# A change to a kernel

A Trainium2 kernel in raw Bass. Each change is traced through the code before it is run; then its result is given, and at the end why.

## The inputs

From the reference program:

~~~python
D_MODEL = 2048
BATCH = 1
SEQ = 256
DEPTH = 2
ROPE_THETA = 10000.0
RMS_EPS = 1e-6
DIFF_SUBLN_EPS = 1e-5
A_HEAD_DIM = 128
A_HEADS = D_MODEL // 256
A_WIDTH = A_HEADS * A_HEAD_DIM
MOBA_BLOCK = 256
MOBA_TOPK = 3
MOBA_Q_CHUNK = 64
B_HEAD_DIM = 128
B_HEADS = D_MODEL // 512
B_WIDTH = 2 * B_HEADS * B_HEAD_DIM
DENSE_Q_BLOCK = 128
EVEN_IN = 3 * A_WIDTH + 3 * B_WIDTH
EVEN_OUT = A_WIDTH + B_WIDTH
C_HEAD_DIM = 64
C_Q_HEADS = D_MODEL // C_HEAD_DIM
C_KV_HEADS = C_Q_HEADS // 8
C_WINDOW = 128
C_Q_WIDTH = C_Q_HEADS * C_HEAD_DIM
C_KV_WIDTH = C_KV_HEADS * C_HEAD_DIM
ODD_IN = C_Q_WIDTH + 2 * C_KV_WIDTH
FFN_HIDDEN = -(-8 * D_MODEL // (3 * 256)) * 256
N_EVEN = (DEPTH + 1) // 2
N_ODD = DEPTH // 2
N_MOD = 6
kernel_name = "hybrid_moba_diff_swa_adaln_trunk"
_drawn_inputs = setup_inputs
def setup_inputs(seed: int = 0) -> dict:
    key = jax.random.key(seed)
    ks = jax.random.split(key, 17)
    def nrm(k, shape, s):
        return jax.random.normal(k, shape, jnp.float32) * s
    return {
        "x": nrm(ks[0], (BATCH, SEQ, D_MODEL), 1.0),
        "c": nrm(ks[1], (BATCH, D_MODEL), 1.0),
        "ada_w": nrm(ks[2], (DEPTH, D_MODEL, N_MOD * D_MODEL), 0.5 * D_MODEL ** -0.5),
        "ada_b": nrm(ks[3], (DEPTH, N_MOD * D_MODEL), 0.02),
        "ab_w_in": nrm(ks[4], (N_EVEN, D_MODEL, EVEN_IN), D_MODEL ** -0.5),
        "ab_w_out": nrm(ks[5], (N_EVEN, EVEN_OUT, D_MODEL), EVEN_OUT ** -0.5),
        "diff_lambda": nrm(ks[6], (N_EVEN, 4, B_HEAD_DIM), 0.1),
        "diff_subln": 1.0 + nrm(ks[7], (N_EVEN, 2 * B_HEAD_DIM), 0.02),
        "swa_w_in": nrm(ks[8], (N_ODD, D_MODEL, ODD_IN), D_MODEL ** -0.5),
        "swa_b_in": nrm(ks[9], (N_ODD, ODD_IN), 0.02),
        "swa_w_out": nrm(ks[10], (N_ODD, C_Q_WIDTH, D_MODEL), C_Q_WIDTH ** -0.5),
        "swa_b_out": nrm(ks[11], (N_ODD, D_MODEL), 0.02),
        "swa_sinks": nrm(ks[12], (N_ODD, C_Q_HEADS), 0.5),
        "ffn_w_in": nrm(ks[13], (DEPTH, D_MODEL, 2 * FFN_HIDDEN), D_MODEL ** -0.5),
        "ffn_w_out": nrm(ks[14], (DEPTH, FFN_HIDDEN, D_MODEL), FFN_HIDDEN ** -0.5),
        "final_norm": 1.0 + nrm(ks[15], (D_MODEL,), 0.02),
    }
def setup_inputs(seed=0):
    import zlib
    import numpy as np
    out = dict(_drawn_inputs(seed))
    spreads = {}
    factors = {'diff_subln': 8.0,
     'swa_b_in': 8.0,
     'swa_b_out': 8.0,
     'swa_sinks': 8.0,
     'final_norm': 2.741}
    for name, (base, spread) in spreads.items():
        noise = np.random.default_rng([zlib.crc32(name.encode()), seed]).standard_normal(out[name].shape)
        drawn = base * np.exp(spread * noise) if base else spread * noise
        out[name] = jnp.asarray(drawn.astype(out[name].dtype))
    for name, factor in factors.items():
        out[name] = (out[name] * factor).astype(out[name].dtype)
    return out
~~~

## The kernel

This version passes the check below. Parts that the changes do not touch are left out, as marked.

~~~python
from contextlib import ExitStack
import numpy as np
import concourse.bass as bass
from concourse import mybir
ALU = mybir.AluOpType
ACT = mybir.ActivationFunctionType
F32 = mybir.dt.float32
F32R = mybir.dt.float32r
BF16 = mybir.dt.bfloat16
AX_X = mybir.AxisListType.X
ds = bass.ds
P = 128
D = 2048
SEQ = 256
TT = SEQ // P
NT = 512
KT = D // P
NB = D // NT
# ... lines 19 to 22 left out
PAIRS = 4
# ... lines 24 to 28 left out
RMS_EPS = 1e-6
# ... lines 30 to 32 left out
USED_CREDIT = PAIRS
ADA_CREDIT = START_SLOTS
EVAC_CREDIT = 2
HT_CREDIT = 2
class Phase:
    def __init__(self, prev, n, blocks, pairs, ada, src=None, src0=0, evacs=None, lag=0):
        self.n, self.blocks, self.pairs, self.ada, self.lag = n, blocks, pairs, ada, lag
        self.evacs = blocks if evacs is None else evacs
        self.quads = blocks * pairs // 2
        self.src, self.src0 = src, src0
        self.quad0 = prev.quad0 + prev.n * prev.quads if prev else 0
        self.block0 = prev.block0 + prev.n * prev.evacs if prev else 0
# ... lines 45 to 49 left out
    def pair(self, i, p):
        return 2 * self.quad0 + i * (2 * self.quads) + p
# ... lines 52 to 61 left out
        last = max(u for u in range(self.quads) if u % RAW == t % RAW)
        return self.quads - last + t
    def used(self, i, b):
# ... lines 65 to 88 left out
C_PE = {0: "scores", 3: "pT01", 4: "pT23", 6: "out", 7: "yT"}
# ... lines 90 to 106 left out
def kernel_program(nc, T):
    chain = []
# ... lines 109 to 116 left out
    AB_OUT = phase(1, 4, 8, 7, src="ab_out", lag=7)
    FFN = []
    C_KV = C_Q = C_OUT = None
    for layer in range(2):
# ... lines 121 to 129 left out
        if layer == 0:
            C_KV = phase(1, 1, 8, 0, src="swa_in")
            C_Q = phase(4, 1, 8, 0, src="swa_in", src0=4)
            C_OUT = phase(1, 4, 8, 0, src="swa_out", evacs=8)
    assert chain[-1].ada0 == 96
    with ExitStack() as ctx:
        def sb(name, shape, dt=F32):
            return ctx.enter_context(nc.sbuf_tensor(name, shape, dt))
        def sem(name):
            return ctx.enter_context(nc.semaphore(name))
# ... lines 140 to 148 left out
        spare = sb("spare", [P, 2048])
        cond = sb("cond", [P, D])
        work = sb("work", [P, 4096])
        gate = sb("gate", [P, D])
        ident = sb("ident", [P, P])
        ident_b = sb("ident_b", [P, P], BF16)
        mask_own = sb("mask_own", [P, P], BF16)
        mask_prev = sb("mask_prev", [P, P], BF16)
# ... lines 157 to 162 left out
        ssq = sb("ssq", [P, 8])
        early_root = sb("early_root", [P, 2])
        squares = sb("squares", [P, TT, NB])
        rstd = sb("rstd", [P, 8])
# ... lines 167 to 173 left out
        ps = ctx.enter_context(nc.psum_tensor("ps", [P, 8 * 512], F32))
        def bank(b, n=1):
            return ps[:, b * 512:(b + n) * 512]
# ... lines 177 to 193 left out
        upd = work[:, 2048:3072].rearrange("p (t n) -> p t n", t=TT)
        bias_o = ada_raw[:, 0, 3, :]
        half_c = [ada_raw[:, 0, 1:3, :]] + [work[:, a:a + 1024].rearrange("p (t n) -> p t n", t=TT) for a in (2048, 3072, 0)]
        xn = work[:, :].rearrange("p (t n) -> p t n", t=TT)
# ... lines 198 to 202 left out
        squared = xT_lo[:, :, :].rearrange("p k s -> p (k s)").rearrange("p (t n) -> p t n", t=TT)
# ... lines 204 to 208 left out
        final_landed = sem("final_norm_landed")
# ... lines 210 to 215 left out
        pair_used = sem("pair_used")
        evacuated = sem("evacuated")
# ... lines 218 to 221 left out
        mods_ready = sem("mods_ready")
        ssq_done = sem("ssq_done")
        ms_done = sem("mean_square_done")
        root_done = sem("root_done")
# ... lines 226 to 231 stand in the diff
        xh_done = sem("xT_hi_done")
        xl_done = sem("xT_lo_done")
        x0T_done = sem("first_xT_done")
        x0m_done = sem("first_xT_modulated")
# ... lines 236 to 272 left out
        def _(sp):
            sp.dma_start(cond[:, :], T["c"].partition_broadcast(P)).then_inc(s_cond, 16)
            def ada(ph, i, a):
                q = ph.ada_tile(i, a)
                sp.wait_ge(ada_done, ADA_CREDIT + q - ADA_RAW + 1)
                sp.dma_start(ada_slot[a % ADA_RAW], T["ada"][q]).then_inc(ada_landed[a % ADA_RAW], 16)
            def start_tile(m):
                if m >= START_SLOTS:
                    sp.wait_ge(ada_done, ADA_CREDIT + m - START_SLOTS + 1)
                sp.dma_start(ada_slot[m % START_SLOTS], T["ada"][m]).then_inc(ada_landed[m % START_SLOTS], 16)
            def weights(ph, i, t):
                sp.wait_ge(lo_ready, LO_CREDIT + 2 * (ph.quad(i, t) - ph.raw_distance(t) + 1))
                sp.dma_start(raw[:, t % RAW, :, :].rearrange("p a n -> p (a n)"),
                             T[ph.src][ph.src0 + i * ph.quads + t]).then_inc(raw_landed[t % RAW], 16)
            def body(ph, i, first=False):
                for t in range(ph.quads):
                    weights(ph, i, t)
                    for a in ph.ada_after(t):
                        if ph is FFN[1][0][0] and first and a == 0:
                            sp.wait_ge(evacuated, EVAC_CREDIT + C_OUT.block0 + 5)
                        ada(ph, i, a)
            for j in range(8):
                start_tile(4 * j)
                start_tile(4 * j + 1)
                if j == 0:
                    for t in range(TT):
                        sp.dma_start(x[:, t, :], T["x"][:, t, :]).then_inc(x_landed[t], 16)
# ... lines 300 to 302 left out
                for t in range((3 * j + 1) // 2, (3 * j + 4) // 2):
                    if t == 3:
                        sp.wait_ge(s_setup, 1)
# ... lines 306 to 308 left out
            for n, ph in enumerate(chain):
                if ph is START or ph is AB0:
                    continue
                if chain[n - 1].quads % RAW:
                    sp.wait_ge(lo_ready, LO_CREDIT + 2 * ph.quad0)
# ... lines 314 to 320 stand in the diff
        @block.gpsimd
        def _(pool):
            pool.sem_inc(lo_ready, LO_CREDIT)
            pool.sem_inc(pair_used, USED_CREDIT)
            pool.sem_inc(ada_done, ADA_CREDIT)
            pool.sem_inc(evacuated, EVAC_CREDIT)
            pool.sem_inc(hidT_done, HT_CREDIT)
            pool.sem_inc(hTl_done, HT_CREDIT)
            for dst, name in ((ident[:, :], "ident"), (rope_ab[:, :, :, :], "rope_ab"), (rope_c[:, :, :, :], "rope_c"),
                              (ada_bias[:, :, :, :], "ada_bias"), (masks, "masks")):
                pool.dma_start(dst, T[name]).then_inc(s_const, 16)
            for dst, name in ((subln[:, :], "subln"), (sinks[:, :], "sinks"), (lam_rows, "lam")):
                pool.dma_start(dst, T[name].partition_broadcast(P)).then_inc(s_const, 16)
            for c in range(5):
                if c == 0:
                    pool.wait_ge(xT_done, 8)
                else:
                    pool.wait_ge(evacuated, EVAC_CREDIT + C_KV.block0 + c)
                pool.dma_start(bias_c, T["swa_b_in"][c].partition_broadcast(P)).then_inc(bias_landed, 16)
            for n in range(NB):
# ... lines 341 to 348 stand in the diff
                t = p // 2
                if p % 2 == 0:
                    act.wait_ge(raw_landed[t % RAW], 16 * ph.raw_fills(i, t))
# ... lines 352 to 369 stand in the diff
                    act.wait_ge(xT_done, 4 * (n - 1) + c + 1)
                    for k in range(2):
                        kt = 4 * c + k
                        o = ps[:, kt * SEQ:(kt + 1) * SEQ]
                        last = nc.scalar.activation(o, o, ACT.Identity, bias=shift[:, kt:kt + 1],
                                                    scale=scale[:, kt:kt + 1])
                    last.then_inc(mod_act, 1)
                def halve(c):
                    act.wait_ge(mod_act, 4 * (n - 1) + c + 1)
                    act.wait_ge(mod_dve, 4 * (n - 1) + c + 1)
                    nc.scalar.activation(xT_hi[:, 4 * c:4 * c + 4, :],
                                         bank(2 * c, 2).rearrange("p (k s) -> p k s", k=4), ACT.Copy).then_inc(xh_done, 1)
# ... lines 382 to 392 left out
            def copy_qT(u):
                act.wait_ge(qT_done, u + 1)
                nc.scalar.activation(qT, bank(4, 2).rearrange("p (h s) -> p h s", h=4), ACT.Copy).then_inc(qT_copied, 1)
            def copy_kT(u):
                act.wait_ge(kT_done, u + 1)
                nc.scalar.activation(kT, bank(6, 2).rearrange("p (h s) -> p h s", h=4), ACT.Copy).then_inc(kT_copied, 1)
            def copy_v(u):
                act.wait_ge(pair_used, UNIT[u][0].used(UNIT[u][1], 2) if u else USED_CREDIT + AB0.pair(0, 22))
                nc.scalar.activation(v_ab, bank(2 * (u % 2) if u else 2, 2).rearrange("p (t n) -> p t n", t=TT),
                                     ACT.Copy).then_inc(v_copied, 1)
            def exps(u, scale, pr, c=False):
# ... lines 404 to 406 left out
                for t in range(TT):
                    for h in range(4):
                        src = ps[:, 4 * 512 + 256 * h:4 * 512 + 256 * h + 256] if t else \
                            ps[:, 6 * 512 + 128 * h:6 * 512 + 128 * h + 128]
                        last = nc.scalar.activation(pr[:, h, 128 * t:128 + 256 * t], src, ACT.Exp,
                                                    bias=negtop[:, t, h:h + 1], scale=scale,
                                                    accum_out=den[:, t, h:h + 1])
                last.then_inc(probs_done, 1)
            def copy_pT(dst, done):
                act.wait_ge(pT_done, done)
                nc.scalar.activation(dst, bank(7)[:, 0:384], ACT.Copy).then_inc(pT_act, 1)
            def sub_norm(u):
# ... lines 419 to 427 left out
                nc.scalar.activation(rstd[:, 4:8], ssq[:, 4:8], ACT.Sqrt).then_inc(sub_root, 1)
            def y_hi(u, at, n, b):
                act.wait_ge(yT_done, u + 1)
                nc.scalar.activation(hT_hi[:, ds(at, n), :], ps[:, b * 512:b * 512 + n * SEQ].rearrange("p (k s) -> p k s", k=n),
                                     ACT.Copy).then_inc(yTh_done, 1)
            act.wait_ge(s_cond, 16)
            nc.scalar.activation(cond[:, :], cond[:, :], ACT.Silu).then_inc(s_silu_c, 1)
# ... lines 435 to 444 stand in the diff
                    last = nc.scalar.activation(xn[:, t, c * NT:(c + 1) * NT], x[:, t, c * NT:(c + 1) * NT], ACT.Copy,
                                                scale=rstd[:, t:t + 1])
                last.then_inc(xn_done, 1)
            normalise(0)
            for j in range(8):
# ... lines 450 to 454 left out
                for k in range(2):
                    kt = 2 * j + k
                    o = ps[:, (6 + j % 2) * 512 + k * SEQ:(6 + j % 2) * 512 + (k + 1) * SEQ]
                    last = nc.scalar.activation(o, o, ACT.Identity, bias=mod[:, 0, 0, kt:kt + 1],
                                                scale=mod[:, 0, 1, kt:kt + 1])
                last.then_inc(x0m_done, 1)
                act.wait_ge(x0m_done, j + 1)
                nc.scalar.activation(xT_hi[:, 2 * j:2 * j + 2, :], bank(6 + j % 2).rearrange("p (k s) -> p k s", k=2),
                                     ACT.Copy).then_inc(x0h_done, 1)
# ... lines 464 to 502 left out
            for n in range(32):
# ... lines 504 to 508 left out
                if n in (19, 21, 29):
                    j = (19, 21, 29).index(n)
                    square(j, EVAC_CREDIT + AB_OUT.block0 + j + 1)
            def root_table():
                nc.scalar.activation(early_root[:, :], ssq[:, 2:4], ACT.Sqrt)
            def to_norm(n, ph, nxt):
# ... lines 515 to 522 stand in the diff
                def silu_step(ph, h0, j, b):
                    blk = ph.block0 + j
                    act.wait_ge(pair_used, USED_CREDIT + 2 * ph.quad0 + 8 * (j + 1))
                    act.wait_ge(evacuated, blk + 1)
                    nc.scalar.activation(silu[:, b, :, :],
                                         bank(2 * b, 2).rearrange("p (t n) -> p t n", t=TT)[:, :, 0:HB],
                                         ACT.Silu).then_inc(silu_done, 1)
                def hidden_hi(h0, j, b):
                    act.wait_ge(hidT_done, HT_CREDIT + h0 + j + 1)
                    nc.scalar.activation(hT_hi[:, ds(2 * j, 2), :], bank(4 + b).rearrange("p (k s) -> p k s", k=2),
                                         ACT.Copy).then_inc(hTh_done, 1)
# ... lines 534 to 566 left out
            def c_stages(g):
# ... lines 568 to 578 left out
                if g == 11:
                    act.wait_ge(kT_done, 5)
                    nc.scalar.activation(kT_c[:, 0:4, :], bank(4, 2).rearrange("p (g s) -> p g s", g=4), ACT.Copy)
                    nc.scalar.activation(kT_c[:, 4:8, :], bank(6, 2).rearrange("p (g s) -> p g s", g=4),
                                         ACT.Copy).then_inc(kT_copied, 1)
                for c in range(4):
                    for half, at in ((0, 6), (1, 10)):
                        if g == 8 * (c + 1) + at:
                            act.wait_ge(qT_done, 5 + 2 * c + half)
                            nc.scalar.activation(qT[:, 2 * half:2 * half + 2, :],
                                                 bank(2).rearrange("p (h s) -> p h s", h=2), ACT.Copy).then_inc(qT_copied, 1)
# ... lines 590 to 593 left out
            for n in range(32):
                hi(C_OUT, 0, n)
                c_stages(32 + n)
                if n in (25, 29):
                    square((n - 25) // 4, EVAC_CREDIT + C_OUT.block0 + 5 + (n - 25) // 4)
            square(2, EVAC_CREDIT + C_OUT.block0 + 7)
# ... lines 600 to 607 stand in the diff
            stt = nc.vector.scalar_tensor_tensor
            def lo(ph, i, p):
                dve.wait_ge(hi_ready, ph.pair(i, p) + 1)
                tt(w_lo[:, p % PAIRS, :, :], raw[:, (p // 2) % RAW, 2 * (p % 2):2 * (p % 2) + 2, :],
                   w_hi[:, p % PAIRS, :, :].bitcast(F32), ALU.subtract).then_inc(lo_ready, 1)
            def tile(slot, q):
                nc.vector.scalar_tensor_tensor(
                    out=ada_slot[slot], in0=ada_slot[slot], scalar=1.0, in1=cond[:, :], op0=ALU.mult, op1=ALU.mult,
                    accum_out=mod_row[:, ds(q, 1)]).then_inc(ada_done, 1)
# ... lines 617 to 625 left out
            def with_bias(layer, vec, n):
                dve.drain()
                tt(mod[:, layer, vec:vec + n, :], mod[:, layer, vec:vec + n, :], ada_bias[:, layer, vec:vec + n, :],
                   ALU.add).then_inc(mods_ready, 1)
            def gate_row(n):
# ... lines 631 to 653 stand in the diff
                    dve.wait_ge(xT_done, 4 * (n - 1) + c + 1)
                    for k in range(2, 4):
                        kt = 4 * c + k
                        o = ps[:, kt * SEQ:(kt + 1) * SEQ]
                        last = nc.vector.tensor_scalar(o, o, scale[:, kt:kt + 1], shift[:, kt:kt + 1], ALU.mult, ALU.add)
# ... lines 659 to 663 left out
                dve.drain()
# ... lines 665 to 674 left out
            def rope(dst, src, table, t, heads, d):
                half = d // 2
# ... lines 677 to 682 left out
                dve.drain()
                last = tt(dst, dst, tmp, ALU.add)
                return last
            def ab_rope(i, b):
                if i:
                    dve.wait_ge(pair_used, UNIT[i][0].used(UNIT[i][1], b))
                else:
                    dve.wait_ge(pair_used, USED_CREDIT + AB0.pair(0, 23 + b))
                dst, slot = nat_k if b else nat, (i + b) % 2 if i else AB0_SLOT[b + 1]
                for t in range(TT):
                    last = rope(dst[:, t, :].rearrange("p (h d) -> p h d", h=4),
                                bank(2 * slot + t).rearrange("p (h d) -> p h d", h=4), rope_ab, t, 4, 128)
                    dve.drain()
                nc.vector.engine_nop().then_inc(evacuated, 1)
                nc.vector.engine_nop().then_inc(roped, 1)
            def tops(u, scale, c_at=None):
# ... lines 699 to 701 left out
                dve.drain()
                if c_at is None:
                    nc.vector.tensor_scalar(negtop[:, :, :], top[:, :, :], -scale, None, ALU.mult).then_inc(top_done, 1)
# ... lines 705 to 708 left out
                dve.drain()
                for t in range(TT):
                    tt(sinkd[:, t, :], sink, top[:, t, :], ALU.subtract)
                nc.vector.tensor_scalar(negtop[:, :, :], top[:, :, :], -1.0, None, ALU.mult).then_inc(top_done, 1)
            def recip(u, r=0, c=False):
                dve.wait_ge(probs_done, u + 1)
                if c:
                    tt(den[:, :, :], den[:, :, :], sinke[:, :, :], ALU.add)
                    dve.drain()
                nc.vector.reciprocal(rden[:, r, :, :], den[:, :, :])
                dve.drain()
            def combine(u):
# ... lines 721 to 726 left out
                dve.drain()
# ... lines 728 to 733 left out
            def copy_pT(dst, done, b):
                dve.wait_ge(pT_done, done)
                nc.vector.tensor_copy(dst, bank(b)[:, 0:384]).then_inc(pT_dve, 1)
            def y_out(u, kind, r=0):
                dve.wait_ge(o_done, u + 1)
                n, d = (4, 64) if kind == "C" else (4, 128)
                if kind == "B":
                    dve.wait_ge(sub_sq, u - 1)
                    nc.vector.tensor_scalar(ssq[:, 4:8], ssq[:, 4:8], 1.0 / 256, SUBLN_EPS, ALU.mult, ALU.add).then_inc(sub_ms, 1)
                    dve.wait_ge(sub_root, u - 1)
                    nc.vector.reciprocal(rstd[:, 4:8], rstd[:, 4:8])
                    dve.drain()
                    nc.vector.tensor_scalar(rstd[:, 4:8], rstd[:, 4:8], 1.0 - LAMBDA_INIT, None, ALU.mult)
                    dve.drain()
# ... lines 748 to 753 left out
                else:
                    for t in range(TT):
                        src = bank(4 + t) if kind == "A" else bank(3)[:, 256 * t:256 * t + 256]
# ... lines 757 to 760 left out
            def y_lo(u, at, n, b):
                dve.wait_ge(yTh_done, u + 1)
                tt(hT_lo[:, ds(at, n), :], ps[:, b * 512:b * 512 + n * SEQ].rearrange("p (k s) -> p k s", k=n),
                   hT_hi[:, ds(at, n), :].bitcast(F32), ALU.subtract).then_inc(yTl_done, 1)
            def setup():
# ... lines 766 to 775 left out
                dve.drain()
                nc.vector.tensor_reduce(lam[:, 0:2], prod, AX_X, ALU.add).then_inc(s_setup, 1)
# ... lines 778 to 782 left out
            for j in range(8):
# ... lines 784 to 791 left out
                if j:
                    lo(AB0, 0, 3 * j - 1)
                if j == 7:
                    lo(AB0, 0, 21)
# ... lines 796 to 802 stand in the diff
            lo(AB0, 0, 22)
            residue(7)
            lo(AB0, 0, 23)
            def ab_stage(stage, u, kind):
# ... lines 807 to 819 left out
            def ab(i, prev):
                for n in range(24):
# ... lines 822 to 825 left out
                    if i == 1 and n == 3:
                        dve.wait_ge(lam_exp, 1)
                        tt(lam[:, 0:1], lam[:, 3:4], lam[:, 2:3], ALU.subtract)
                        dve.drain()
# ... lines 830 to 841 left out
                        combine(i - 1)
                    if n == 12:
                        y_out(i - 1, prev)
                    if n not in (5, 11):
# ... lines 846 to 866 stand in the diff
            for n in range(32):
                lo(AB_OUT, 0, n)
                ab_stage(TAIL_DVE.get(n), 3, "B")
                if n == 4:
# ... lines 871 to 873 left out
                if n == 16:
                    gate_row(0)
                if n in (17, 19, 27):
                    j = (17, 19, 27).index(n)
# ... lines 878 to 888 stand in the diff
                def gated(ph, h0, j, b):
                    dve.wait_ge(silu_done, h0 + j + 1)
                    dve.wait_ge(hidT_done, h0 + j + 1)
                    tt(hid[:, b, :, :], bank(2 * b, 2).rearrange("p (t n) -> p t n", t=TT)[:, :, HB:2 * HB],
                       silu[:, b, :, :], ALU.mult).then_inc(evacuated, 1)
                def hidden_lo(h0, j, b):
                    dve.wait_ge(hTh_done, h0 + j + 1)
                    tt(hT_lo[:, ds(2 * j, 2), :], bank(4 + b).rearrange("p (k s) -> p k s", k=2),
                       hT_hi[:, ds(2 * j, 2), :].bitcast(F32), ALU.subtract).then_inc(hTl_done, 1)
                for s, (fin, fout) in enumerate(FFN[layer]):
# ... lines 899 to 911 left out
                    def used(j):
                        return USED_CREDIT + 2 * fout.quad0 + fout.pairs * (j + 1)
                    def out_body(i, first=False):
                        for b in range(2):
                            for p in range(fout.pairs):
                                lo(fout, i, b * fout.pairs + p)
                                if first and b == 0:
# ... lines 919 to 922 left out
                                    if s == 0 and p == 4:
                                        with_bias(layer, 5, 1)
                                elif p == 3:
                                    if first and s == 0:
                                        gate_row(1 + 2 * layer)
                                    update(2 * i + b - 1, 1 - b, used(2 * i + b - 1))
                                ada_behind(fout, i, b * fout.pairs + p)
                    body(0, True)
                    repeat(dve, 1, fin.n, body)
# ... lines 932 to 940 stand in the diff
            def biased(ph, i, c):
                dve.wait_ge(pair_used, ph.used(i, 0))
                dve.wait_ge(bias_landed, 16 * (c + 1))
                tt(q_c, bank(2 if c == 1 else 0, 2).rearrange("p (t n) -> p t n", t=TT),
                   bias_c.unsqueeze(1).broadcast_to([P, TT, NT]), ALU.add).then_inc(evacuated, 1)
                dve.drain()
            def first_half(b):
                dve.wait_ge(pair_used, USED_CREDIT + C_OUT.pair(0, 4 * b + 4))
                dve.wait_ge(bo_landed, 16 * (b + 1))
                dve.drain()
                tt(half_c[b], bank(0, 2).rearrange("p (t n) -> p t n", t=TT),
                   bias_o.unsqueeze(1).broadcast_to([P, TT, NT]), ALU.add).then_inc(evacuated, 1)
            def c_keys():
                for t in range(TT):
                    rope(k_c[:, t, :, 0, 0:64], q_c[:, t, 0:256].rearrange("p (h d) -> p h d", h=4), rope_c, t, 4, 64)
                    dve.drain()
                    nc.vector.tensor_copy(k_c[:, t, :, 1, 64:128], k_c[:, t, :, 0, 0:64])
                nc.vector.tensor_copy(v_c, q_c[:, :, 256:512]).then_inc(roped, 1)
            def c_stages(g):
# ... lines 960 to 981 left out
                for c in range(4):
                    if g == 8 * (c + 1) + 3:
                        if c == 0:
                            dve.wait_ge(kT_done, 5)
                        for t in range(TT):
                            last = rope(nat[:, t, :].rearrange("p (h d) -> p h d", h=8),
                                        q_c[:, t, :].rearrange("p (h d) -> p h d", h=8), rope_c, t, 8, 64)
                            if t == 0:
                                dve.drain()
# ... lines 991 to 996 left out
                    c_stages(8 * c + p)
            def both_halves(b):
                dve.wait_ge(pair_used, USED_CREDIT + C_OUT.pair(0, 4 * b + 20))
                h = half_c[b]
# ... lines 1001 to 1018 stand in the diff
                if n == 20:
# ... lines 1020 to 1033 stand in the diff
            mm = nc.tensor.matmul
            def tr(out, in_):
                return nc.tensor.transpose(out, in_, ident[:, :])
            def pair(ph, i, b, p, slot, hi, lo, q=None, ps0=0, ps1=None):
                q = b * ph.pairs + p if q is None else q
                ps1 = ph.pairs if ps1 is None else ps1
                pe.wait_ge(lo_ready, LO_CREDIT + ph.pair(i, q) + 1)
                for k in range(2):
                    kt = 2 * p + k
                    for t in range(TT):
                        out = bank(2 * slot + t)
                        tok = slice(t * P, (t + 1) * P)
                        mm(out, hi[:, kt, tok], w_hi[:, q % PAIRS, k, :], start=(kt == 2 * ps0), stop=False)
                        mm(out, hi[:, kt, tok], w_lo[:, q % PAIRS, k, :], start=False, stop=False)
                        last = mm(out, lo[:, kt, tok], w_hi[:, q % PAIRS, k, :], start=False,
                                  stop=(kt == 2 * ps1 - 1))
                last.then_inc(pair_used, 1)
            def spread_gate(n, vec):
                pe.wait_ge(mods_ready, GATES_AT[n])
                for c in range(KT):
# ... lines 1054 to 1067 stand in the diff
                    pe.wait_ge(x0l_done, j - 1)
                for k in range(2):
                    kt, at = 2 * j + k, (6 + j % 2) * 512 + k * SEQ
                    for t in range(TT):
                        last = tr(ps[:, at + t * P:at + (t + 1) * P], xn[:, t, kt * P:(kt + 1) * P])
# ... lines 1073 to 1080 left out
            def k_transposes(i):
                pe.wait_ge(roped, 2 * i + 2)
                for h in range(4):
                    for t in range(TT):
                        last = tr(ps[:, 6 * 512 + h * SEQ + t * P:6 * 512 + h * SEQ + (t + 1) * P],
                                  nat_k[:, t, h * P:(h + 1) * P])
                last.then_inc(kT_done, 1)
            def scores(q, k, prev_mask):
                for h in range(4):
                    s0 = ps[:, 6 * 512 + h * P:6 * 512 + (h + 1) * P]
# ... lines 1091 to 1101 stand in the diff
                    last = tr(bank(b)[:, k * P:(k + 1) * P], src[:, k * P:(k + 1) * P])
                last.then_inc(pT_done, 1)
            def outputs(pTs, v, o0, o1):
                for h, pT in enumerate(pTs):
                    mm(o0(h), pT[:, 0:P], v(h, 0), start=True, stop=True)
                for h, pT in enumerate(pTs):
                    mm(o1(h), pT[:, P:2 * P], v(h, 0), start=True, stop=False)
# ... lines 1109 to 1156 left out
            def ab(i, prev):
                for b in range(3):
                    if b == (i > 1):
                        pe.wait_ge(v_copied, i)
                    else:
                        pe.wait_ge(evacuated, EVAC_CREDIT + (2 * i + 1 if b == 2 else 2 * i))
# ... lines 1163 to 1178 left out
            for n, (b, p) in enumerate(AB_OUT_ORDER):
                if p == 0 and b == 1:
                    pe.wait_ge(v_copied, 4)
                elif p == 0:
                    pe.wait_ge(evacuated, AB_OUT.block(0, b) + 1)
                if n == 12:
                    pe.wait_ge(yTl_done, 4)
                pair(AB_OUT, 0, b, p, b % 2, hT_hi, hT_lo, q=n)
                ab_stage(TAIL_PE.get(n), 3, "B")
                if n == 12:
# ... lines 1189 to 1195 stand in the diff
                        pe.wait_ge(evacuated, ph.block(i, b) + 1)
                        for p in range(ph.pairs):
                            if first and b == 0 and x_at is not None and p % 2 == 0:
                                pe.wait_ge(xl_done, 4 * (x_at - 1) + max(p // 2, slot) + 1)
                            if before:
                                before(i, b, p, first)
                            pair(ph, i, b, p, (slot + b) % 2, hi, lo)
# ... lines 1203 to 1206 left out
            def ffn(layer, n_norm):
                h0 = 22 * layer
                for s, (fin, fout) in enumerate(FFN[layer]):
                    def hid_transposes(j, b):
                        pe.wait_ge(evacuated, EVAC_CREDIT + fin.block0 + j + 1)
# ... lines 1212 to 1226 left out
                                hid_transposes(2 * fin.n - 1, 1)
                            if s == 0 and p == fout.pairs - 1:
                                spread_gate(1 + 2 * layer, G2[layer])
                    blocks(fin, xT_hi, xT_lo, x_at=n_norm if s == 0 else None, behind=behind_in)
                    blocks(fout, hT_hi, hT_lo, before=before_out, behind=behind_out)
# ... lines 1232 to 1238 stand in the diff
                for k in range(8):
                    for t in range(TT):
                        last = tr(ps[:, 4 * 512 + k * SEQ + t * P:4 * 512 + k * SEQ + (t + 1) * P],
                                  k_c[:, t, k // 2, k % 2, :])
                last.then_inc(kT_done, 1)
            def c_stages(g, part=0):
                for w in range(C_UNITS):
                    u, c, half, stage = 4 + w, w // 2, w % 2, C_PE.get(g - c_base(w))
# ... lines 1247 to 1278 left out
                for c in range(4):
                    for half, at in ((0, 2), (1, 6)):
                        if g == 8 * (c + 1) + at:
                            pe.wait_ge(roped, 10 + c)
                            if c:
                                pe.wait_ge(pT_dve, 2 * (4 + 2 * c - 2 + half))
# ... lines 1285 to 1289 left out
            for c in range(4):
                for p in range(8):
                    if p == 0:
                        if c:
                            c_stages(8 * c, 1)
                        pe.wait_ge(evacuated, C_Q.block(c, 0) + (2 if c > 1 else 1))
                    pair(C_Q, c, 0, p, c == 0, xT_hi, xT_lo)
                    c_stages(8 * c + p, 0 if c == 0 or p else 2)
            for n, (b, p) in enumerate(C_OUT_ORDER):
# ... lines 1299 to 1303 left out
                if k == 0 and n != 20:
                    pe.wait_ge(evacuated, EVAC_CREDIT + C_OUT.block0 + (4 + max(b - 1, 0) if late else b))
                if b == 0:
                    pe.wait_ge(yTl_done, 5 + p)
# ... lines 1308 to 1314 stand in the diff
    k = w.shape[0]
    t = w.reshape(k // 512, 4, P, blocks, NT)
    return np.ascontiguousarray(t.transpose(3, 0, 2, 1, 4)).reshape(-1, P, 4 * NT)
def rope_table(dim):
    freq = np.float32(10000.0) ** (-np.arange(0, dim, 2, dtype=np.float32) / np.float32(dim))
    angle = np.arange(SEQ, dtype=np.float32)[:, None] * freq[None, :]
# ... lines 1321 to 1365 left out
def kernel(**inputs):
# ... lines 1367 to 1370 left out
    T = {k: nc.dram_tensor(f"in_{k}", v.shape, F32, kind="ExternalInput").ap() for k, v in arrays.items()}
    T["out"] = nc.dram_tensor("out", (SEQ, D), F32, kind="ExternalOutput").ap()
    for name in ("x", "out"):
        T[name] = T[name].rearrange("(t p) d -> p t d", p=P)
# ... lines 1375 to 1377 left out
~~~

## The check

Each version is built for the chip and then run in the instruction-level simulator with its race detector on. The run must end, and the outputs must be finite and agree with the reference within bounds. A version can fail by a data race, a semaphore race, a deadlock, NaN or inf, wrong values, a read of memory that it has not written, or a refusal by the build. The simulator fills memory that was never written with NaN and refuses most reads of bytes that still belong to an earlier tile. The race detector takes semaphore waits and drains, with what follows from them, as order. Queue order serves between TensorE's matmuls and transposes, except in the row-tile case below; on another engine it does not order a compute instruction's write after an earlier compute instruction's read, whatever the distance. It also counts as data races, when nothing orders them, two engines on one PSUM bank and 32-partition quadrant, reads included; two matmuls from different row tiles of one tiling mode into one bank and quadrant; and two Pool instructions in which different Q7 cores both read or both write the same 16 partitions, the cores being counted from each operand's start partition. A wait on an engine's compute instruction covers its earlier compute instructions. Most reads of SBUF or PSUM bytes last written under another tensor's name are refused, padding included.

## Change 1, to the kernel above

~~~diff
--- before.py
+++ after.py
@@ -226,6 +226,12 @@
         x_half = sem("x_half_updated")
         rstd_done = sem("rstd_done")
         xn_done = sem("xn_done")
+        ssq_half = [sem(f"ssq_done{t}") for t in range(TT)]
+        ms_half = [sem(f"mean_square_done{t}") for t in range(TT)]
+        root_half = [sem(f"root_done{t}") for t in range(TT)]
+        rstd_last = sem("rstd_done_last_tile")
+        xn_dve = [sem(f"xn_done_dve{t}") for t in range(TT)]
+        xn_act = sem("xn_done_act")
         xT_done = sem("xT_done")
         mod_act = sem("modulated_act")
         mod_dve = sem("modulated_dve")
@@ -314,7 +320,7 @@
                 body(ph, 0, True)
                 repeat(sp, 1, ph.n, lambda i: body(ph, i))
             for n in range(4):
-                sp.wait_ge(xn_done, 16 + n + 1)
+                sp.wait_ge(xn_done, 4 + n + 1)
                 half = slice(n % 2 * (D // 2), (n % 2 + 1) * (D // 2))
                 sp.dma_start(T["out"][:, n // 2, half], xn[:, n // 2, half]).then_inc(out_landed, 16)
             sp.wait_ge(out_landed, 64)
@@ -341,8 +347,8 @@
                 if n:
                     pool.wait_ge(evacuated, EVAC_CREDIT + C_OUT.block0 + n)
                 pool.dma_start(bias_o, T["swa_b_out"][n].partition_broadcast(P)).then_inc(bo_landed, 16)
-            pool.wait_ge(evacuated, EVAC_CREDIT + chain[-1].block0 + 4)
-            pool.dma_start(gate[:, :], T["final_norm"].partition_broadcast(P)).then_inc(final_landed, 16)
+            pool.wait_ge(evacuated, EVAC_CREDIT + FFN[1][0][1].block0)
+            pool.dma_start(spare[:, :], T["final_norm"].partition_broadcast(P)).then_inc(final_landed, 16)
         @block.scalar
         def _(act):
             def hi(ph, i, p):
@@ -352,18 +358,28 @@
                 act.wait_ge(pair_used, ph.pair(i, p) + 1)
                 nc.scalar.activation(w_hi[:, p % PAIRS, :, :], raw[:, t % RAW, 2 * (p % 2):2 * (p % 2) + 2, :],
                                      ACT.Copy).then_inc(hi_ready, 1)
-            def square(j, ready, half=None):
+            def square_tile(j, t):
+                return nc.scalar.activation(squared[:, t, ds(j * NT, NT)], x[:, t, ds(j * NT, NT)], ACT.Square,
+                                            accum_out=squares[:, t, ds(j, 1)])
+            def square(j, ready):
+                act.wait_ge(evacuated, ready)
                 for t in range(TT):
-                    if half is None or t:
-                        act.wait_ge(evacuated, ready)
-                    else:
-                        act.wait_ge(x_half, half)
-                    last = nc.scalar.activation(squared[:, t, ds(j * NT, NT)], x[:, t, ds(j * NT, NT)], ACT.Square,
-                                                accum_out=squares[:, t, ds(j, 1)])
-                return last
-            def norm(n):
-                act.wait_ge(ms_done, n + 1)
-                nc.scalar.activation(rstd[:, 2:4], ssq[:, 2:4], ACT.Sqrt).then_inc(root_done, 1)
+                    square_tile(j, t)
+            def norm(n, ready):
+                act.wait_ge(x_half, n)
+                square_tile(NB - 1, 0).then_inc(ssq_half[0], 1)
+                act.wait_ge(ms_half[0], n)
+                nc.scalar.activation(rstd[:, 2:3], ssq[:, 2:3], ACT.Sqrt).then_inc(root_half[0], 1)
+                act.wait_ge(evacuated, ready)
+                square_tile(NB - 1, 1).then_inc(ssq_half[1], 1)
+                act.wait_ge(ms_half[1], n)
+                nc.scalar.activation(rstd[:, 3:4], ssq[:, 3:4], ACT.Sqrt).then_inc(root_half[1], 1)
+                if n == 4:
+                    return
+                act.wait_ge(rstd_last, n)
+                for c in range(2, 4):
+                    nc.scalar.activation(xn[:, 1, c * NT:(c + 1) * NT], x[:, 1, c * NT:(c + 1) * NT], ACT.Copy,
+                                         scale=rstd[:, 1:2]).then_inc(xn_act, 1)
             def norm_out(n, nxt):
                 shift, scale = mod[:, n // 2, 3 * (n % 2), :], mod[:, n // 2, 3 * (n % 2) + 1, :]
                 def modulate(c):
@@ -435,10 +451,10 @@
             for t in range(TT):
                 act.wait_ge(x_landed[t], 16)
                 for j in range(NB):
-                    last = nc.scalar.activation(squared[:, t, ds(j * NT, NT)], x[:, t, ds(j * NT, NT)], ACT.Square,
-                                                accum_out=squares[:, t, ds(j, 1)])
+                    last = square_tile(j, t)
             last.then_inc(ssq_done, 1)
-            norm(0)
+            act.wait_ge(ms_done, 1)
+            nc.scalar.activation(rstd[:, 2:4], ssq[:, 2:4], ACT.Sqrt).then_inc(root_done, 1)
             act.wait_ge(rstd_done, 1)
             def normalise(c):
                 for t in range(TT):
@@ -515,8 +531,7 @@
                 root_table()
                 hi(nxt, 0, 0)
                 hi(nxt, 0, 1)
-                square(NB - 1, EVAC_CREDIT + ph.block0 + ph.n * ph.evacs, n).then_inc(ssq_done, 1)
-                norm(n)
+                norm(n, EVAC_CREDIT + ph.block0 + ph.n * ph.evacs)
                 norm_out(n, nxt)
             def ffn(layer):
                 h0 = 22 * layer
@@ -600,8 +615,7 @@
             to_norm(3, C_OUT, FFN[1][0][0])
             ffn(1)
             root_table()
-            square(NB - 1, EVAC_CREDIT + chain[-1].block0 + 4, 4).then_inc(ssq_done, 1)
-            norm(4)
+            norm(4, EVAC_CREDIT + chain[-1].block0 + 4)
         @block.vector
         def _(dve):
             tt = nc.vector.tensor_tensor
@@ -631,23 +645,49 @@
                 dve.wait_ge(gate_spread, n + 1)
                 nc.vector.tensor_copy(gate[:, :], bank(4, 4)).then_inc(gate_copied, 1)
                 dve.drain()
-            def norm(n, meanwhile=None):
-                dve.wait_ge(ssq_done, n + 1)
+            def first_norm():
+                dve.wait_ge(ssq_done, 1)
                 nc.vector.tensor_reduce(ssq[:, 0:2], squares[:, :, :], AX_X, ALU.add)
                 dve.drain()
                 nc.vector.tensor_scalar(ssq[:, 2:4], ssq[:, 0:2], 1.0 / D, RMS_EPS, ALU.mult, ALU.add).then_inc(ms_done, 1)
-                if meanwhile:
-                    meanwhile()
-                dve.wait_ge(root_done, n + 1)
+                dve.wait_ge(root_done, 1)
                 nc.vector.reciprocal(rstd[:, 0:2], rstd[:, 2:4]).then_inc(rstd_done, 1)
                 dve.drain()
-                if n in (0, 4):
+            def mean_square(n, t):
+                dve.wait_ge(ssq_half[t], n)
+                nc.vector.tensor_reduce(ssq[:, t:t + 1], squares[:, t, :], AX_X, ALU.add)
+                dve.drain()
+                nc.vector.tensor_scalar(ssq[:, 2 + t:3 + t], ssq[:, t:t + 1], 1.0 / D, RMS_EPS, ALU.mult,
+                                        ALU.add).then_inc(ms_half[t], 1)
+            def inverse(n, t):
+                dve.wait_ge(root_half[t], n)
+                last = nc.vector.reciprocal(rstd[:, t:t + 1], rstd[:, 2 + t:3 + t])
+                dve.drain()
+                return last
+            def normalise(t, c):
+                nc.vector.tensor_scalar(xn[:, t, c * NT:(c + 1) * NT], x[:, t, c * NT:(c + 1) * NT],
+                                        rstd[:, t:t + 1], None, ALU.mult).then_inc(xn_dve[t], 1)
+            def norm(n, used):
+                j = slice((NB - 1) * NT, NB * NT)
+                dve.wait_ge(pair_used, used)
+                for t in range(TT):
+                    tt(upd[:, t, :], bank(2 + t), gate[:, j], ALU.mult)
+                    if t == 0:
+                        dve.drain()
+                        tt(x[:, 0, j], x[:, 0, j], upd[:, 0, :], ALU.add).then_inc(x_half, 1)
+                mean_square(n, 0)
+                tt(x[:, 1, j], x[:, 1, j], upd[:, 1, :], ALU.add).then_inc(evacuated, 1)
+                inverse(n, 0)
+                if n == 4:
                     return
-                for c in range(4):
-                    for t in range(TT):
-                        last = nc.vector.tensor_scalar(xn[:, t, c * NT:(c + 1) * NT], x[:, t, c * NT:(c + 1) * NT],
-                                                       rstd[:, t:t + 1], None, ALU.mult)
-                    last.then_inc(xn_done, 1)
+                normalise(0, 0)
+                normalise(0, 1)
+                mean_square(n, 1)
+                normalise(0, 2)
+                inverse(n, 1).then_inc(rstd_last, 1)
+                normalise(1, 0)
+                normalise(0, 3)
+                normalise(1, 1)
             def norm_out(n, nxt):
                 shift, scale = mod[:, n // 2, 3 * (n % 2), :], mod[:, n // 2, 3 * (n % 2) + 1, :]
                 def modulate(c):
@@ -796,7 +836,7 @@
                 start_tile(4 * j + 3)
                 if j == 0:
                     setup()
-                    norm(0)
+                    first_norm()
                 dve.drain()
                 pair_mods = mod[:, 0, 0:2, 2 * j:2 * j + 2]
                 tt(pair_mods, pair_mods, ada_bias[:, 0, 0:2, 2 * j:2 * j + 2], ALU.add).then_inc(mods_ready, 1)
@@ -846,21 +886,13 @@
                         ada_behind(*UNIT[i], n)
                     if n == 12:
                         ada_behind(*UNIT[i], 11)
-            def update(j, b, used, last=False):
+            def update(j, b, used):
                 dve.wait_ge(pair_used, used)
                 src = bank(2 * b, 2).rearrange("p (t n) -> p t n", t=TT)
-                if not last:
-                    tt(upd, src, gate[:, ds(j * NT, NT)].unsqueeze(1).broadcast_to([P, TT, NT]), ALU.mult)
-                    dve.drain()
-                    xs = x[:, :, ds(j * NT, NT)]
-                    tt(xs, xs, upd, ALU.add).then_inc(evacuated, 1)
-                    return
-                for t in range(TT):
-                    tt(upd[:, t, :], src[:, t, :], gate[:, ds(j * NT, NT)], ALU.mult)
-                dve.drain()
-                for t in range(TT):
-                    xs = x[:, t, ds(j * NT, NT)]
-                    tt(xs, xs, upd[:, t, :], ALU.add).then_inc((x_half, evacuated)[t], 1)
+                tt(upd, src, gate[:, ds(j * NT, NT)].unsqueeze(1).broadcast_to([P, TT, NT]), ALU.mult)
+                dve.drain()
+                xs = x[:, :, ds(j * NT, NT)]
+                tt(xs, xs, upd, ALU.add).then_inc(evacuated, 1)
             ab(1, "A")
             ab(2, "A")
             ab(3, "B")
@@ -878,11 +910,11 @@
                     dve.drain()
                     update(j, j % 2, USED_CREDIT + AB_OUT.pair(0, AB_OUT_DONE[j]))
                 ada_behind(AB_OUT, 0, n)
-            def to_norm(n, nxt, last, mods):
+            def to_norm(n, nxt, used, mods):
+                with_bias(*mods)
                 lo(nxt, 0, 0)
                 lo(nxt, 0, 1)
-                last()
-                norm(n, lambda: with_bias(*mods))
+                norm(n, used)
                 norm_out(n, nxt)
             def ffn(layer):
                 h0 = 22 * layer
@@ -932,9 +964,9 @@
                     out_body(0, True)
                     repeat(dve, 1, fout.n, out_body)
                     h0 += 2 * fin.n
-            to_norm(1, FFN[0][0][0], lambda: update(NB - 1, 1, USED_CREDIT + AB_OUT.pair(0, 32), last=True), (0, 3, 2))
+            to_norm(1, FFN[0][0][0], USED_CREDIT + AB_OUT.pair(0, 32), (0, 3, 2))
             ffn(0)
-            to_norm(2, C_KV, lambda: update(NB - 1, 1, USED_CREDIT + 2 * C_KV.quad0, last=True), (1, 0, 3))
+            to_norm(2, C_KV, USED_CREDIT + 2 * C_KV.quad0, (1, 0, 3))
             for p in range(AHEAD, 8):
                 lo(C_KV, 0, p)
             nc.vector.memset(work[:, 0:2048], 0.0)
@@ -1001,18 +1033,16 @@
                 dve.drain()
                 tt(h, bank(2 * (b % 2), 2).rearrange("p (t n) -> p t n", t=TT), h, ALU.add)
                 dve.drain()
-                if b < 3:
-                    tt(h, h, gate[:, ds(b * NT, NT)].unsqueeze(1).broadcast_to([P, TT, NT]), ALU.mult)
-                    dve.drain()
-                    xs = x[:, :, ds(b * NT, NT)]
-                    tt(xs, xs, h, ALU.add).then_inc(evacuated, 1)
-                    return
-                for t in range(TT):
-                    tt(h[:, t, :], h[:, t, :], gate[:, ds(b * NT, NT)], ALU.mult)
-                dve.drain()
-                for t in range(TT):
-                    xs = x[:, t, ds(b * NT, NT)]
-                    tt(xs, xs, h[:, t, :], ALU.add).then_inc((x_half, evacuated)[t], 1)
+                tt(h, h, gate[:, ds(b * NT, NT)].unsqueeze(1).broadcast_to([P, TT, NT]), ALU.mult)
+                dve.drain()
+                xs = x[:, :, ds(b * NT, NT)]
+                tt(xs, xs, h, ALU.add).then_inc(evacuated, 1)
+            def last_first_half():
+                h, j = half_c[3], slice(3 * NT, 4 * NT)
+                tt(h, h, gate[:, j].unsqueeze(1).broadcast_to([P, TT, NT]), ALU.mult)
+                dve.drain()
+                tt(x[:, :, j], x[:, :, j], h, ALU.add)
+                dve.drain()
             for n in range(32):
                 lo(C_OUT, 0, n)
                 c_stages(32 + n)
@@ -1020,14 +1050,19 @@
                     gate_row(2)
                 if n in (22, 26, 30):
                     both_halves((n - 22) // 4)
-            to_norm(3, FFN[1][0][0], lambda: both_halves(3), (1, 3, 2))
+                if n == 24:
+                    last_first_half()
+            to_norm(3, FFN[1][0][0], USED_CREDIT + C_OUT.pair(0, 32), (1, 3, 2))
             ffn(1)
-            update(NB - 1, 1, USED_CREDIT + 2 * (chain[-1].quad0 + chain[-1].n * chain[-1].quads), last=True)
-            norm(4)
+            norm(4, USED_CREDIT + 2 * (chain[-1].quad0 + chain[-1].n * chain[-1].quads))
             dve.wait_ge(final_landed, 16)
             for n in range(4):
+                if n == 0:
+                    mean_square(4, 1)
+                if n == 2:
+                    inverse(4, 1)
                 t, half = n // 2, slice(n % 2 * (D // 2), (n % 2 + 1) * (D // 2))
-                stt(out=xn[:, t, half], in0=x[:, t, half], scalar=rstd[:, t:t + 1], in1=gate[:, half],
+                stt(out=xn[:, t, half], in0=x[:, t, half], scalar=rstd[:, t:t + 1], in1=spare[:, half],
                     op0=ALU.mult, op1=ALU.mult).then_inc(xn_done, 1)
         @block.tensor
         def _(pe):
@@ -1054,14 +1089,18 @@
                     last = tr(ps[:, 4 * 512 + c * P:4 * 512 + (c + 1) * P],
                               mod[:, vec // 6, vec % 6, c:c + 1].broadcast_to([P, P]))
                 last.then_inc(gate_spread, 1)
-            def norm_blocks(n, blocks):
-                for c in blocks:
-                    pe.wait_ge(xn_done, 4 * n + c + 1)
-                    for k in range(4):
-                        kt = 4 * c + k
-                        for t in range(TT):
-                            last = tr(ps[:, kt * SEQ + t * P:kt * SEQ + (t + 1) * P], xn[:, t, kt * P:(kt + 1) * P])
-                    last.then_inc(xT_done, 1)
+            def norm_blocks(n):
+                for t, c in ((0, 0), (0, 1), (1, 0), (1, 1), (0, 2), (0, 3), (1, 2), (1, 3)):
+                    if t == 0:
+                        pe.wait_ge(xn_dve[0], 4 * (n - 1) + c + 1)
+                    elif c < 2:
+                        pe.wait_ge(xn_dve[1], 2 * (n - 1) + c + 1)
+                    else:
+                        pe.wait_ge(xn_act, 2 * (n - 1) + c - 1)
+                    for kt in range(4 * c, 4 * c + 4):
+                        last = tr(ps[:, kt * SEQ + t * P:kt * SEQ + (t + 1) * P], xn[:, t, kt * P:(kt + 1) * P])
+                    if t:
+                        last.then_inc(xT_done, 1)
             def first_blocks(j):
                 pe.wait_ge(xn_done, j // 2 + 1)
                 if j >= 2:
@@ -1091,11 +1130,10 @@
                     s1 = 4 * 512 + h * SEQ
                     mm(s0, ident_b[:, :], mask_own[:, :], start=True, stop=False)
                     mm(s0, q(h)[:, 0:P], k(h)[:, 0:P], start=False, stop=True)
+                    mm(ps[:, s1:s1 + SEQ], q(h)[:, P:SEQ], k(h)[:, 0:SEQ], start=True, stop=False)
                     if prev_mask:
-                        mm(ps[:, s1:s1 + P], ident_b[:, :], mask_prev[:, :], start=True, stop=False)
-                    mm(ps[:, s1:s1 + P], q(h)[:, P:SEQ], k(h)[:, 0:P], start=not prev_mask, stop=True)
-                    mm(ps[:, s1 + P:s1 + SEQ], ident_b[:, :], mask_own[:, :], start=True, stop=False)
-                    last = mm(ps[:, s1 + P:s1 + SEQ], q(h)[:, P:SEQ], k(h)[:, P:SEQ], start=False, stop=True)
+                        mm(ps[:, s1:s1 + P], ident_b[:, :], mask_prev[:, :], start=False, stop=False)
+                    last = mm(ps[:, s1 + P:s1 + SEQ], ident_b[:, :], mask_own[:, :], start=False, stop=True)
                 last.then_inc(scores_done, 1)
             def p_transposes(src, b):
                 for k in range(3):
@@ -1189,7 +1227,7 @@
                     spread_gate(0, G1[0])
                 if n == 14:
                     pe.wait_ge(gate_copied, 1)
-            norm_blocks(1, range(4))
+            norm_blocks(1)
             def blocks(ph, hi, lo, slot=0, x_at=None, before=None, behind=None):
                 def body(i, first=False):
                     for b in range(ph.blocks):
@@ -1232,7 +1270,7 @@
                     pe.wait_ge(gate_copied, 2 + 2 * layer)
                     h0 += 2 * fin.n
             ffn(0, 1)
-            norm_blocks(2, range(4))
+            norm_blocks(2)
             blocks(C_KV, xT_hi, xT_lo, x_at=2)
             def c_key_transposes():
                 pe.wait_ge(roped, 9)
@@ -1308,7 +1346,7 @@
                 pair(C_OUT, 0, b, p, b % 2 if late else 0, hT_hi, hT_lo, q=n, ps0=4 * late, ps1=4 + 4 * late)
                 c_stages(g, 0 if k else 2)
             pe.wait_ge(gate_copied, 3)
-            norm_blocks(3, range(4))
+            norm_blocks(3)
             ffn(1, 3)
     return nc
 def quads(w, blocks):
~~~

### Trace

**Step 1. Hunks in order.**
- Semaphores: ten new ones, split per token tile (`ssq_half`, `ms_half`, `root_half`, `xn_dve`), plus `rstd_last` and `xn_act`.
- SP: the output waits become `xn_done >= 4+n+1`.
- Pool: `final_norm` goes to `spare`, under an earlier `evacuated` threshold.
- ACT: `square_tile`; `norm(n, ready)` does tile 0, then tile 1, then two quarters of `xn[:,1,:]`.
- DVE: `first_norm`, `mean_square`, `inverse`, `normalise`, and a `norm` that absorbs the last update (banks 2 and 3). `update` loses `last`.
- DVE `to_norm`: `with_bias` moves to the front.
- DVE C_OUT: `both_halves` is simplified and `last_first_half` comes at n=24.
- DVE tail: statistics are interleaved, and `spare` is the operand.
- PE: `norm_blocks` goes per tile; `scores` uses one 256-column matmul plus masks.

**Step 2. Tile-0 handshake, n=1.** DVE waits `pair_used`, writes `upd[:,0]` from bank 2, drains, then updates x tile 0 and increments `x_half` to 1. ACT waits `x_half >= 1`, squares, and sets `ssq_half[0]` to 1. DVE, having issued the `upd[:,1]` product, waits for that, reduces, drains and sets `ms_half[0]` to 1. ACT runs Sqrt on column 2 and sets `root_half[0]` to 1. Every semaphore here gets one increment per n=1..4 and every wait is `n`. Norm 0 keeps `ssq_done`, `ms_done` and `root_done`, each waited at 1. Counts match.

**Step 3. Is `upd[:,1]` read before it lands?** Its product is followed by `mean_square(n, 0)`, whose `dve.drain()` stands before `tt(x[:, 1, j], ... upd[:, 1, :] ...)`. Ordered.

**Step 4. Can the two engines wait on each other?** ACT waits `evacuated` only after `ms_half[0]`. DVE issues the tile-1 add after `mean_square(n,0)`, before waiting `root_half[0]`, which ACT has already sent. Next, DVE waits `ssq_half[1]` after two normalises; ACT's second square needs only `evacuated`. `rstd_last` follows `root_half[1]`. No cycle for n=1..3.

**Step 5. Overlap of `upd` with `xn`.** `xn[:,1,0:1024]` is work 2048:3072, exactly `upd`. The tile-0 add reads `upd[:,0]` and later drains follow. The tile-1 add reads `upd[:,1]`; `inverse(n,0)` drains before `normalise(1,0)` and `normalise(1,1)`. ACT writes work 3072:4096 only after `rstd_last`, an increment on a DVE instruction, which covers earlier DVE accesses, including `half_c[2]` from `both_halves(2)`.

**Step 6. First write of `upd` against the previous read.** For n=1..3, `to_norm` now opens with `with_bias`, which starts with `dve.drain()`. For n=4 `ffn(1)` ends just before. The last ordinary update increments `evacuated`; the FFN squares that would wait on it are in left-out lines. The old code entered its last update from the same place with the same `upd` write, so this hunk removes no wait there; the unseen part cannot be decided further.

**Step 7. Statistics columns.** `root_table` reads `ssq[:,2:4]` on ACT before ACT's square, and DVE writes column 2 only after `ssq_half[0]`, column 3 only after `ssq_half[1]`. DVE's read of `ssq[:,t]` is followed by a drain in `inverse`. The ACT read of `rstd[:,1:2]` precedes ACT's next square, which DVE awaits before the next reciprocal. `squares[:,1,:]` is rewritten in later phases, after `rstd_last`.

**Step 8. Increment on an earlier instruction.** `inverse` returns the reciprocal after emitting a drain, and `.then_inc(rstd_last, 1)` attaches to the reciprocal. Its completion is what ACT needs. Nothing printed says that the builder rejects late attachment; this remains a small unknown.

**Step 9. PE counts.** Tile 0: four increments per norm in order c=0..3, waits `4(n-1)+c+1`: 1..4, then 5..8. Tile 1: DVE two per norm, waits `2(n-1)+c+1`; ACT two, waits `2(n-1)+c-1`, giving 1,2, then 3,4, then 5,6. The increment order agrees with DVE's (0,0),(0,1),(0,2),(1,0),(0,3),(1,1). PE's order stalls but does not block.

**Step 10. Banks during the transposes.** Chunk c uses banks 2c and 2c+1. `xT_done` rises after (1,c), when both tiles of the chunk are in. ACT then reads bank 2c and DVE 2c+1, while PE's remaining transposes go to later banks. Banks 2 and 3, read by the update products, are first written at (0,1), which waits a normalise behind drains. No collision.

**Step 11. `last_first_half`.** `half_c[3]` is work 0:1024. Does `first_half(3)` precede n=24? `both_halves(0)` at n=22 waits for pair 20, and the printed late b=0 PE wait needs `EVAC_CREDIT + C_OUT.block0 + 4`, four first halves evacuated. DVE therefore issued it earlier, with drains inside `both_halves(0)`. `gate_row(2)` ran at n=20 with a drain. Algebra: (first+bias)·gate is added to x, then second·gate in `norm(3)`: the same sum. Evacuations stay 4+3+1=8, which matches `evacs=8`. Block 3 is late slot 1, banks 2 and 3.

**Step 12. `with_bias` moved.** Only two `lo` calls, the update and part of the norm used to stand before it; none computes an ada tile or increments `mods_ready`. Its order among `mods_ready` increments is unchanged. Later drains order DVE's modulation reads.

**Step 13. Scores.** Per head, s1 is 256 columns in bank 4 or 5. The wide matmul with `start=True` sets the bits, then masks with `start=False` accumulate on the two halves. The Trainium skill's PSUM page says a start matmul clears bits over the whole bank but leaves data, so head 1's start does not spoil head 0's finished sum. s0 lies in bank 6. Columns s1:s1+P never see `stop=True`; the same page says that flag has no effect on hardware. Values equal the old ones.

**Step 14. Final phase.** `final_norm` fills all 2048 columns of `spare`, and DVE waits `final_landed`. Other users of `spare` are in left-out lines; the DMA waits for every evacuation before the first output phase of layer 1. `mean_square(4,1)` waits for ACT's fourth tile-1 square; `inverse(4,1)` drains before tile 1 is scaled. `xn_done` gets 4 from ACT at the start and 4 from DVE now; SP waits 5..8. PE's `j // 2 + 1` stays at most 4.

**Step 15. Operand rules.** The new products in `norm` take one PSUM and one SBUF input; reductions are [P,4] to [P,1]; ACT Copy with a per-partition scale already serves norm 0. The ten semaphores add little, though the total is not printed.

**Step 16. Weighing.** No printed line leads to a fault. The riskiest new access is the load into `spare`, closed on its read side by `final_landed` and on its write side only by the `evacuated` wait, with earlier users unseen. Next is ACT writing `xn[:,1,1024:2048]`, closed by `act.wait_ge(rstd_last, n)`. The forecast is a pass.

Verdict before the run: it passes the check (chance of passing: 82 in 100).

### Result

The version passed the check. It also gave the right result on a Trainium2 chip.

## Why change 1 passed

A near version deadlocked:

~~~text
DeadlockException: Deadlock detected!
simulate(): machine quiescent with 11 timeline(s) still parked — deadlock:
  Core 0: DVE waits for PL, PL waits for DVE.
  The program has branches, so an instruction said to be still to come may never run.
  Core 0: DVE is stuck at I-7371 (EventSemaphore, just before kernel.py:674): final_norm_landed (Sem112) is 0 and must be >= 16. PL I-1800 (DMACopy, kernel.py:351) would add 16, but PL is stuck at it.
  Core 0: PL is stuck at I-1800 (DMACopy, kernel.py:351): evacuated (Sem120) is 94 and must be >= 95. DVE I-7380 (TensorTensor, kernel.py:679) would add 1, but comes 8 instructions after I-7371, where DVE is stuck.
[cut]
~~~

From that version to this one:

~~~diff
--- before.py
+++ after.py
@@ -348,6 +348,6 @@
                     pool.wait_ge(evacuated, EVAC_CREDIT + C_OUT.block0 + n)
                 pool.dma_start(bias_o, T["swa_b_out"][n].partition_broadcast(P)).then_inc(bo_landed, 16)
-            pool.wait_ge(evacuated, EVAC_CREDIT + chain[-1].block0 + 4)
-            pool.dma_start(gate[:, :], T["final_norm"].partition_broadcast(P)).then_inc(final_landed, 16)
+            pool.wait_ge(evacuated, EVAC_CREDIT + FFN[1][0][1].block0)
+            pool.dma_start(spare[:, :], T["final_norm"].partition_broadcast(P)).then_inc(final_landed, 16)
         @block.scalar
         def _(act):
@@ -1055,6 +1055,6 @@
             to_norm(3, FFN[1][0][0], USED_CREDIT + C_OUT.pair(0, 32), (1, 3, 2))
             ffn(1)
+            norm(4, USED_CREDIT + 2 * (chain[-1].quad0 + chain[-1].n * chain[-1].quads))
             dve.wait_ge(final_landed, 16)
-            norm(4, USED_CREDIT + 2 * (chain[-1].quad0 + chain[-1].n * chain[-1].quads))
             for n in range(4):
                 if n == 0:
@@ -1063,5 +1063,5 @@
                     inverse(4, 1)
                 t, half = n // 2, slice(n % 2 * (D // 2), (n % 2 + 1) * (D // 2))
-                stt(out=xn[:, t, half], in0=x[:, t, half], scalar=rstd[:, t:t + 1], in1=gate[:, half],
+                stt(out=xn[:, t, half], in0=x[:, t, half], scalar=rstd[:, t:t + 1], in1=spare[:, half],
                     op0=ALU.mult, op1=ALU.mult).then_inc(xn_done, 1)
         @block.tensor
~~~

The place most exposed to a hang is the end: DVE needs `final_norm` from Pool, and Pool paces that load by DVE's `evacuated`. In the near version DVE ran `dve.wait_ge(final_landed, 16)` before `norm(4, ...)`. Pool waited for `EVAC_CREDIT + chain[-1].block0 + 4`. The message gives that as 95 with the semaphore at 94. The missing increment is the `.then_inc(evacuated, 1)` on the tile-1 add inside `norm(4, ...)`, behind DVE's own wait, so each engine waited for the other.

Here two edits each cut that cycle. `norm(4, ...)` stands before the wait. Pool needs only `EVAC_CREDIT + FFN[1][0][1].block0`, evacuations that all precede `norm(4, ...)`. Either edit alone was not run. The earlier load needs the third edit: DVE still multiplies by `gate[:, j]` in the last update, so the norm weights go to `spare[:, :]`, and `stt` reads them there after `final_landed`. The earlier users of `spare` are left out; the detector reported no race.

In the original kernel the same 95 was safe because `update(..., last=True)` and `norm(4)` preceded the DVE wait. The rule comes from code and message: a wait must not stand before the instruction whose increment its setter needs.

The trace in hindsight. The forecast was right. Step 14 came nearest: it gave the new Pool threshold and the read after `final_landed`, but never stated that `norm(4, ...)` comes before that wait. Step 4 limited its conclusion to "No cycle for n=1..3", so the place where the near version hung was not closed.

Step 4 is also false in "which ACT has already sent": nothing orders `root_half[0]` before DVE's tile-1 add or its wait. ACT sends it once `ms_half[0]` is met, independently of that add, so the wait can be met.

The pass settles step 8's doubt, since the builder took the increment on the reciprocal after its drain. In simulation it also settles step 6's unseen squares and step 14's unseen users of `spare`. Step 11 leaned on the unseen `C_OUT_ORDER`.

To carry over. When a load's pacing wait or the wait for its landing moves, check that the increment the loader needs is issued before the consumer's wait, and that an earlier load does not overwrite an operand still in use.
